# A change to a kernel

A Trainium2 kernel in Tile. Each change is traced through the code before it is run; then its result is given, and at the end why.

## The inputs

From the reference program:

~~~python
D_MODEL = 1024
BATCH = 1
SEQ = 1024
DEPTH = 1
GRID_W = 64
CTX_LEN = 256
HEAD_DIM = 64
A_HEADS = 8
A_KV_HEADS = 2
A_GROUPS = A_HEADS // A_KV_HEADS
B_HEADS = 8
B_KV_HEADS = 2
B_GROUPS = B_HEADS // B_KV_HEADS
WINDOW = 128
BLOCK = 128
ROPE_THETA = 10000.0
D_FF = 2816
CONV_WIDTH = 3
LN_EPS = 1e-5
QK_EPS = 1e-6
N_MOD = 6
DEEPNORM_ALPHA = (2.0 * DEPTH) ** 0.25
DEEPNORM_BETA = (8.0 * DEPTH) ** -0.25
OFF_QA = 0
OFF_KA = OFF_QA + A_HEADS * HEAD_DIM
OFF_VA = OFF_KA + A_KV_HEADS * HEAD_DIM
OFF_QB = OFF_VA + A_KV_HEADS * HEAD_DIM
OFF_KB = OFF_QB + B_HEADS * HEAD_DIM
OFF_VB = OFF_KB + B_KV_HEADS * HEAD_DIM
OFF_GA = OFF_VB + B_KV_HEADS * HEAD_DIM
OFF_GB = OFF_GA + D_MODEL
IN_COLS = OFF_GB + D_MODEL
kernel_name = "hybrid_window_axial_gqa_convffn_dit_layer"
_drawn_inputs = setup_inputs
def setup_inputs(seed: int = 0) -> dict:
    key = jax.random.key(seed)
    ks = jax.random.split(key, 24)
    f32 = jnp.float32
    def normal(k, shape, scale):
        return jax.random.normal(k, shape, f32) * scale
    L = DEPTH
    return {
        "x": normal(ks[0], (BATCH, SEQ, D_MODEL), 1.0),
        "c": normal(ks[1], (BATCH, D_MODEL), 1.0),
        "ctx": normal(ks[2], (BATCH, CTX_LEN, D_MODEL), 1.0),
        "c_ctx": normal(ks[3], (D_MODEL,), 1.0),
        "w_mod": normal(ks[4], (L, D_MODEL, N_MOD * D_MODEL), 0.5 * D_MODEL ** -0.5),
        "b_mod": normal(ks[5], (L, N_MOD * D_MODEL), 0.02),
        "w_in": normal(ks[6], (L, D_MODEL, IN_COLS), D_MODEL ** -0.5),
        "b_in": normal(ks[7], (L, IN_COLS), 0.02),
        "attn_sink": normal(ks[8], (L, A_HEADS), 0.5),
        "q_norm_g": 1.0 + normal(ks[9], (L, HEAD_DIM), 0.05),
        "k_norm_g": 1.0 + normal(ks[10], (L, HEAD_DIM), 0.05),
        "w_branch_a": normal(ks[11], (L, A_HEADS * HEAD_DIM, D_MODEL), (A_HEADS * HEAD_DIM) ** -0.5),
        "w_branch_b": normal(ks[12], (L, B_HEADS * HEAD_DIM, D_MODEL), (B_HEADS * HEAD_DIM) ** -0.5),
        "w_out": normal(ks[13], (L, D_MODEL, D_MODEL), DEEPNORM_BETA * D_MODEL ** -0.5),
        "ln1_g": 1.0 + normal(ks[14], (L, D_MODEL), 0.05),
        "ln1_b": normal(ks[15], (L, D_MODEL), 0.02),
        "w_up": normal(ks[16], (L, D_MODEL, 2 * D_FF), D_MODEL ** -0.5),
        "conv_w": normal(ks[17], (L, CONV_WIDTH, 2 * D_FF), CONV_WIDTH ** -0.5),
        "conv_b": normal(ks[18], (L, 2 * D_FF), 0.02),
        "w_down": normal(ks[19], (L, D_FF, D_MODEL), DEEPNORM_BETA * D_FF ** -0.5),
        "ln2_g": 1.0 + normal(ks[20], (L, D_MODEL), 0.05),
        "ln2_b": normal(ks[21], (L, D_MODEL), 0.02),
    }
def setup_inputs(seed=0):
    import zlib
    import numpy as np
    out = dict(_drawn_inputs(seed))
    spreads = {}
    factors = {'ctx': 8.0,
     'c_ctx': 4.175,
     'b_mod': 6.204,
     'b_in': 8.0,
     'attn_sink': 8.0,
     'q_norm_g': 8.0,
     'k_norm_g': 8.0,
     'w_branch_a': 3.036,
     'ln1_b': 2.857,
     'conv_b': 8.0,
     'ln2_b': 2.756}
    for name, (base, spread) in spreads.items():
        noise = np.random.default_rng([zlib.crc32(name.encode()), seed]).standard_normal(out[name].shape)
        drawn = base * np.exp(spread * noise) if base else spread * noise
        out[name] = jnp.asarray(drawn.astype(out[name].dtype))
    for name, factor in factors.items():
        out[name] = (out[name] * factor).astype(out[name].dtype)
    return out
~~~

## The kernel

This version passes the check below. Parts that the changes do not touch are left out, as marked.

~~~python
from contextlib import ExitStack
import concourse.bass as bass
import concourse.tile as tile
from concourse import mybir
from concourse._compat import with_exitstack
F32 = mybir.dt.float32
R32 = mybir.dt.float32r
AF = mybir.ActivationFunctionType
ALU = mybir.AluOpType
AX = mybir.AxisListType
P = 128
D = 1024
T = 1024
NC = 256
KT = 8
NT = 8
HD = 64
NK = T + NC
FF = 2816
NF = FF // P
GRID = 64
LN_EPS = 1e-5
QK_EPS = 1e-6
ALPHA = 2.0 ** 0.25
HALF = 512
POOL_LO = (), (2, 5, 8)
PLAG = 1
VL = 1
NXT = 17
LAG = 3, 3
FILL_END = 26
XPOS = 2
SPAN = 0.8, 1.0
SPLIT_F = 4
LN1_D = 3500.0, 4500.0, 1500.0, 500.0
LN2_D = 2500.0, 5000.0, 1500.0, 700.0
LN2_S = slice(0, 512), slice(512, 768), slice(768, 1024)
YD = 5000.0, 2200.0
PH = 1, 1
GAP = 1
GLE = "vector", "vector", "vector", "vector"
LN1_S = slice(0, 512), slice(512, 768), slice(768, 1024)
VOFF = 0.0
UHE = "scalar", "scalar"
ULE = "gpsimd", "vector"
WDL = "vector"
GL = "vector"
VSPAN = 1.0
VSC = 0, 1
@with_exitstack
def layer_kernel(
    ctx: ExitStack,
    tc: tile.TileContext,
    xT, ctxT, c_row, cc_row, wmodT, bmod, w_kv, w_qa, w_qb, w_g, b_kv, b_qa, b_qb, b_g,
    sink, qg, kg, w_a, w_b, w_out, ln1, ln2, w_up, conv, convb, w_dn,
    rope_c, rope_s, ident_in, mask_in, out,
):
    nc = tc.nc
    PSUM = bass.MemoryType.PSUM
    def split(src, hi, lo, hi_eng, lo_eng):
        if hi_eng is nc.scalar:
            nc.scalar.copy(hi, src)
        elif hi_eng is nc.gpsimd:
            nc.gpsimd.tensor_scalar(out=hi, in0=src, scalar1=1.0, scalar2=0.0, op0=ALU.mult, op1=ALU.add)
        else:
            hi_eng.tensor_copy(hi, src)
        lo_eng.tensor_tensor(out=lo, in0=src, in1=hi.bitcast(F32), op=ALU.subtract)
    def mm3(ps, a, b, start, stop):
        nc.tensor.matmul(ps, a[0], b[0], start=start, stop=False)
        nc.tensor.matmul(ps, a[0], b[1], start=False, stop=False)
        nc.tensor.matmul(ps, a[1], b[0], start=False, stop=stop)
    const = ctx.enter_context(tc.tile_pool(name="const", bufs=1, side="left"))
    def ctile(shape, dt, name):
        return const.tile(shape, dt, tag=name, name=name)
    ident = ctile([P, P], F32, "ident")
# ... lines 76 to 91 left out
    mhalf = ctile([P, 8], F32, "mhalf")
# ... lines 93 to 95 left out
    hp = tc.alloc_tile_pool(name="hp", bufs=1, side="left", reuse_waits="tile")
    hfree = list(range(19))
    hslot = {}
    def ht(name, shape=(P, T), dt=F32):
        hslot[name] = n = hfree.pop(0)
        return hp.tile(list(shape), dt, tag=f"H{n}", name=name, bufs=1)
    def hput(*names):
        for n in names:
            hfree.append(hslot.pop(n))
    ph1 = tc.alloc_tile_pool(name="ph1", bufs=1, side="right", reuse_waits="tile")
    ps1 = tc.alloc_tile_pool(name="ps1", bufs=8, space=PSUM, reuse_waits="tile")
    def acc_tile(name, dt=F32):
        return ps1.tile([P, 512], dt, tag="acc", name=name)
    ropec = ph1.tile([P, NT, HD], F32, tag="ropec", name="ropec")
    ropes = ph1.tile([P, NT, HD], F32, tag="ropes", name="ropes")
    gcol = ph1.tile([P, 2, HD], F32, tag="gcol", name="gcol")
    def pw(name, shape=(P, 512), dt=F32):
        return ph1.tile(list(shape), dt, tag="pw", name=name, bufs=6)
    def raw(name):
        return ph1.tile([P, 512], F32, tag="raw", name=name, bufs=3)
    def wsplit(wr, nm, le="vector"):
        wh = ph1.tile([P, 512], R32, tag="wp", name=f"wh{nm}", bufs=8)
        wl = ph1.tile([P, 512], R32, tag="wp", name=f"wl{nm}", bufs=8)
        split(wr, wh, wl, nc.scalar, getattr(nc, le))
        return wh, wl
    def bias_tile(src, nm):
        b = ph1.tile([P, 512], F32, tag="bias", name=nm, bufs=2)
        nc.sync.dma_start(b, src.partition_broadcast(P))
        return b
    hTp = tc.alloc_tile_pool(name="hTp", bufs=1, side="right", reuse_waits="tile")
# ... lines 126 to 132 left out
    Q = {}
    acc = [acc_tile(f"q1acc{t}") for t in range(NT)]
    for k in range(KT):
# ... lines 136 to 147 left out
        for j in (0, 1):
            col = j * 8 + k
            junk = ph1.tile([P, D], mybir.dt.bfloat16, tag="junk", name=f"junk{j}_{k}")
# ... lines 151 to 154 left out
        nc.scalar.activation(x, x, AF.Identity, bias=modc[:, k:k + 1], scale=modc[:, 8 + k:9 + k])
        hh = hTp.tile([P, T], R32, tag="hT", name=f"hh{k}", bufs=16)
        hl = hTp.tile([P, T], R32, tag="hT", name=f"hl{k}", bufs=16)
# ... lines 158 to 183 left out
    def bc(ap, H):
        return ap.unsqueeze(1).to_broadcast([P, H, HD])
    def rope(eng, dst, src, H, cs, sn, nm, t1=None, t2=None):
        if t1 is None:
            t1, t2 = pw(f"rt1{nm}"), pw(f"rt2{nm}")
        eng.tensor_tensor(out=t1.rearrange("p (h d) -> p h d", d=HD), in0=src.rearrange("p (h d) -> p h d", d=HD),
                          in1=bc(cs, H), op=ALU.mult)
        sv = src.rearrange("p (h r a f) -> p h r a f", r=2, a=2, f=16)
        tv = t2.rearrange("p (h r a f) -> p h r a f", r=2, a=2, f=16)
        sg = sn.rearrange("p (r a f) -> p r a f", r=2, a=2)
        for a in (0, 1):
            eng.tensor_tensor(out=tv[:, :, :, a, :], in0=sv[:, :, :, 1 - a, :],
                              in1=sg[:, :, a, :].unsqueeze(1).to_broadcast([P, H, 2, 16]), op=ALU.mult)
        eng.tensor_tensor(out=dst, in0=t1, in1=t2, op=ALU.add)
    def gfold(dst, gi, t, eng):
        eng.tensor_tensor(out=dst[:, 0], in0=ropec[:, t], in1=gcol[:, gi], op=ALU.mult)
        sv = ropes[:, t].rearrange("p (r a f) -> p r a f", r=2, a=2)
        gv = gcol[:, gi].rearrange("p (r a f) -> p r a f", r=2, a=2)
        dv = dst[:, 1].rearrange("p (r a f) -> p r a f", r=2, a=2)
        for a in (0, 1):
            eng.tensor_tensor(out=dv[:, :, a, :], in0=sv[:, :, a, :], in1=gv[:, :, 1 - a, :], op=ALU.mult)
    def rms_scale(x3, H, nm, sq):
        nc.scalar.activation(sq.rearrange("p (h d) -> p h d", d=HD), x3, AF.Square)
        ss = ph1.tile([P, 8], F32, tag="ss", name=f"ss{nm}", bufs=4)[:, 0:H]
        nc.vector.tensor_reduce(out=ss, in_=sq.rearrange("p (h d) -> p h d", d=HD), axis=AX.X, op=ALU.add)
        nc.vector.tensor_scalar(out=ss, in0=ss, scalar1=1.0 / HD, scalar2=QK_EPS, op0=ALU.mult, op1=ALU.add)
        nc.gpsimd.tensor_tensor(out=ss, in0=ss, in1=mhalf[:, 0:H], op=ALU.pow)
        return ss
    def rms_apply(x3, H, ss):
        nc.vector.tensor_tensor(out=x3, in0=x3, in1=ss.unsqueeze(2).to_broadcast([P, H, HD]), op=ALU.mult)
    def q_evac(br, t, acc, bias):
        if t % 2 == 0:
            Q[br, t] = ht(f"Q{br}_{t}", (P, 2, 512))
        qq = Q[br, t - t % 2]
        q = qq[:, t % 2]
        if br == 0:
            nc.vector.scalar_tensor_tensor(out=q, in0=acc, scalar=0.125, in1=bias, op0=ALU.mult, op1=ALU.add)
        else:
            nc.vector.tensor_tensor(out=q, in0=acc, in1=bias, op=ALU.add)
    def qtile(br, t):
        return Q[br, t - t % 2][:, t % 2]
    def qpost(br, t):
# ... lines 226 to 228 left out
            def r0():
                rope(nc.gpsimd if t % 3 == 2 else nc.vector, q, q, 8, ropec[:, t], ropes[:, t], f"q0_{t}")
            return [r0]
        st = {}
        def s1():
            st["tb"] = ph1.tile([P, 2, HD], F32, tag="tb", name=f"tbq{t}", bufs=4)
            gfold(st["tb"], 0, t, nc.gpsimd)
            st["ss"] = rms_scale(q3, 8, f"q{t}", pw(f"sqq{t}"))
        def s2():
            rms_apply(q3, 8, st["ss"])
            tb = st["tb"]
            rope(nc.gpsimd if t % 3 == 2 else nc.vector, q, q, 8, tb[:, 0], tb[:, 1], f"q1_{t}")
# ... lines 241 to 245 left out
    KL = [ht(f"KL{h}", dt=R32) for h in range(4)]
    KC = ht("KC", (P, 4, NC), R32)
    VT = [ht(f"VT{t}", (P, 2, 4, P), R32) for t in range(5)]
    bias_kv = bias_tile(b_kv, "bias_kv")
    def kv_post(t, kv):
        st = {}
        kb = kv[:, 128:256].rearrange("p (h d) -> p h d", d=HD)
        def s1():
            vt = VT[t // 2][:, t % 2]
            v3 = kv[:, 256:512].rearrange("p (h d) -> p h d", d=HD)
            nc.scalar.copy(vt[:, :, 0:HD], v3)
            tp = pw(f"ktp{t}")
            st["tp"] = tp = [tp[:, n * P:(n + 1) * P] for n in range(4)]
            st["ss"] = rms_scale(kb, 2, f"k{t}", tp[3])
            if t < NT:
                st["tb"] = ph1.tile([P, 2, HD], F32, tag="tb", name=f"tbk{t}", bufs=4)
                gfold(st["tb"], 1, t, nc.vector)
                rope(nc.vector, kv[:, 0:128], kv[:, 0:128], 2, ropec[:, t], ropes[:, t], f"ka{t}", tp[0], tp[1])
            nc.gpsimd.tensor_tensor(out=vt[:, :, HD:P], in0=v3, in1=vt[:, :, 0:HD].bitcast(F32), op=ALU.subtract)
        def s2():
            rms_apply(kb, 2, st["ss"])
            tp = st["tp"]
            if t < NT:
                tb = st["tb"]
                rope(nc.vector, kv[:, 128:256], kv[:, 128:256], 2, tb[:, 0], tb[:, 1], f"kb{t}", tp[2], tp[3])
            else:
                nc.gpsimd.tensor_tensor(out=kb, in0=kb, in1=bc(gcol[:, 1], 2), op=ALU.mult)
            st["ks"] = ks = pw(f"ks{t}", (P, 4, P), R32)
            k3 = kv[:, 0:256].rearrange("p (h d) -> p h d", d=HD)
            split(k3, ks[:, :, 0:HD], ks[:, :, HD:P], nc.vector, nc.vector)
        def s3():
            ks = st["ks"]
            tr = acc_tile(f"ktr{t}", R32).rearrange("p (h q) -> p h q", h=4)
            for h in range(4):
                nc.tensor.transpose(tr[:, h], ks[:, h], identr)
            if t < NT:
                for h in range(4):
                    nc.scalar.copy(KL[h][:, t * P:(t + 1) * P], tr[:, h])
            else:
                nc.scalar.copy(KC[:, :, (t - NT) * P:(t - NT + 1) * P], tr)
# ... lines 286 to 289 left out
    def prefetch(gi, k):
        nm, src, tiles = groups[gi]
        wr = raw(f"w{nm}{k}")
        nc.sync.dma_start(wr, src[k])
        c = None
        if NT in tiles:
            cx = ph1.tile([P, NC], F32, tag="cx", name=f"cx{k}", bufs=2)
            nc.sync.dma_start(cx, ctxT[k])
            nc.scalar.activation(cx, cx, AF.Identity, bias=modx[:, k:k + 1], scale=modx[:, 8 + k:9 + k])
            c = [ph1.tile([P, NC], R32, tag="ch", name=f"c{a}{k}", bufs=4) for a in "hl"]
            split(cx, *c, nc.vector, nc.vector)
        ready[gi, k] = wsplit(wr, f"{nm}{k}", GLE[gi]), c
# ... lines 302 to 305 left out
    def side_step():
        run = flight + queue[:1]
        del queue[:1]
        flight.clear()
        for t in run:
            t.pop(0)()
            if t:
                flight.append(t)
    order = [(gi, k) for gi in range(4) for k in range(KT)]
    prefetch(0, 0)
    for n, (gi, k) in enumerate(order):
        nm, src, tiles = groups[gi]
# ... lines 318 to 330 left out
        if k == KT - 1:
            for t in tiles:
                if gi < 2:
                    kv = ph1.tile([P, 512], F32, tag="kv", name=f"kv{t}", bufs=6)
                    nc.vector.tensor_tensor(out=kv, in0=acc[t], in1=bias_kv, op=ALU.add)
                    queue.append(kv_post(t, kv))
                else:
                    q_evac(0, t, acc[t], bias_qa)
                    queue.append(qpost(0, t))
        elif n % PH[1] < PH[0]:
            side_step()
    while queue or flight:
        side_step()
    hTp.release()
    ph1.release()
    ps1.release()
    opool = tc.alloc_tile_pool(name="opool", bufs=1, side="right", reuse_waits="tile")
    O = {}
    def otile(br, hf, hl, g):
        key = br, hf, hl, g
        if key not in O:
            O[key] = opool.tile([P, 2, HALF], R32, tag="O", name="O%d%d%d%d" % key, bufs=12)
        return O[key]
    att = tc.alloc_tile_pool(name="att", bufs=1, side="right", reuse_waits="tile")
    ps2 = tc.alloc_tile_pool(name="ps2", bufs=1, space=PSUM, reuse_waits="tile")
    dpool = ctx.enter_context(tc.tile_pool(name="dpool", bufs=1, space=bass.MemoryType.DRAM))
    maskr = att.tile([P, 2, P], R32, tag="mask", name="maskr")
    mtmp = att.tile([P, 2, P], F32, tag="ot", name="mtmp")
    nc.sync.dma_start(mtmp.rearrange("p a b -> p (a b)"), mask_in)
    nc.vector.tensor_copy(maskr, mtmp)
    def pt_tile(name, dt=F32):
        return ps2.tile([P, 512], dt, tag="pt", name=name, bufs=3)
    def s_tile(name):
        return ps2.tile([P, T], F32, tag="s", name=name, bufs=2)
    def p_tile(name):
        return att.tile([P, T], F32, tag="p", name=name, bufs=8)
    def small(name, shape):
        return att.tile(list(shape), F32, tag=name.split("_")[0], name=name,
                        bufs=4)
    class Unit:
        def __init__(self, br, i, g):
            self.br, self.i, self.g = br, i, g
            self.id = f"{br}_{i}_{g}"
            if br == 1:
                self.k0, self.w, self.nc_ = 0, T, 2
                self.kt = list(range(10))
            else:
                w = [j for j in (i - 1, i, i + 1) if 0 <= j < NT]
                self.k0, self.w, self.nc_ = w[0] * P, len(w) * P, 1
                self.kt = w + [8, 9]
            self.pc = {}
        def qprep(self):
            nm = self.id
            q3 = qtile(self.br, self.i)[:, self.g * 256:(self.g + 1) * 256].rearrange("p (h d) -> p h d", d=HD)
            qs = att.tile([P, 4, P], R32, tag="qs", name=f"qs{nm}", bufs=1)
# ... lines 386 to 389 left out
            q1 = att.tile([P, 512], R32, tag="q1", name=f"q1{nm}", bufs=2)
            q2 = att.tile([P, 512], R32, tag="q2", name=f"q2{nm}", bufs=2)
# ... lines 392 to 394 left out
            self.q = q1, q2
        def qk(self, o, h, ks, stop=True):
            hs = slice(h * P, (h + 1) * P)
            nc.tensor.matmul(o, self.q[0][:, hs], ks, start=True, stop=False)
            nc.tensor.matmul(o, self.q[1][:, hs], ks, start=False, stop=stop)
        def begin(self):
            self.nm = small(f"nm_{self.id}", (P, 4))
            self.nml = small(f"nml_{self.id}", (P, 4))
            self.sm = small(f"sm_{self.id}", (P, 4))
            self.other = negsink[:, self.g * 4:self.g * 4 + 4]
        def soft(self, s, p, h, nm, sm):
            nc.scalar.activation(p, s, AF.Exp, bias=nm[:, h:h + 1], accum_out=sm[:, h:h + 1])
# ... lines 407 to 432 left out
        def cxp(self):
            kh = self.br * 2 + self.g
            s = s_tile(f"s{self.id}_x")
            for h in range(4):
                self.qk(s[:, h * NC:(h + 1) * NC], h, KC[:, kh])
            self.other = small(f"nmc_{self.id}", (P, 4))
            self.smc = small(f"smc_{self.id}", (P, 4))
            nc.vector.reduce_max(self.other, s.rearrange("p (a b) -> p a b", a=4), axis=AX.X, negate=True)
            p = p_tile(f"p{self.id}_x")
            for h in range(4):
                self.pc[h, 1] = p[:, h * NC:(h + 1) * NC]
                self.soft(s[:, h * NC:(h + 1) * NC], self.pc[h, 1], h, self.other, self.smc)
        def norm(self):
# ... lines 446 to 460 left out
            dn = dpool.tile([4, P], F32, tag="dn", name=f"dn{self.id}", bufs=4)
            nc.sync.dma_start(dn.rearrange("h q -> q h"), self.sm)
            self.rb = att.tile([P, 2, P], F32, tag="rb", name=f"rb{self.id}", bufs=2)
# ... lines 464 to 466 left out
        def score_steps(self):
            steps = [lambda h=h: self.lat(h) for h in range(4)]
            if self.br:
                steps.insert(0, self.cxp)
            return [self.begin] + steps + [self.norm]
        def pslice(self, h, n):
            if self.br and n >= NT:
                return self.pc[h, 1][:, (n - NT) * P:(n - NT + 1) * P]
            return self.pc[h, 0][:, n * P:(n + 1) * P]
        def value_steps(self):
# ... lines 477 to 479 left out
            def tr_step(n):
# ... lines 481 to 483 left out
                hi = att.tile([P, 512], R32, tag="pth", name=f"pth{nm}_{n}", bufs=4)
                lo = att.tile([P, 512], R32, tag="ptl", name=f"ptl{nm}_{n}", bufs=4)
                pooled = n in POOL_LO[self.br]
                if pooled:
                    rw = att.tile([P, 512], F32, tag="ptr", name=f"prw{nm}_{n}", bufs=2)
# ... lines 489 to 495 left out
            def av_step(n):
                first = self.left == len(kt)
                self.left -= 1
                if first:
                    self.av = ps2.tile([P, 512], F32, tag="av", name=f"av{nm}")
                hi, lo = parts.pop(n)
                v = VT[kt[n] // 2][:, kt[n] % 2, vh]
                nc.tensor.matmul(self.av, v, hi, start=first, stop=False)
                nc.tensor.matmul(self.av, v, lo, start=False, stop=self.left == 0)
            def out_step():
                av = self.av
                up = att.tile([HD, 512], F32, tag="up", name=f"up{nm}", bufs=1)
                nc.scalar.copy(up, av[HD:P])
                ot = att.tile([P, 2, P], F32, tag="ot", name=f"ot{nm}", bufs=1)
                for h in range(2):
                    nc.vector.tensor_tensor(out=ot[h * HD:(h + 1) * HD],
                                            in0=av[0:HD].rearrange("p (a b q) -> p a b q", b=2, q=P)[:, :, h],
                                            in1=up.rearrange("p (a b q) -> p a b q", b=2, q=P)[:, :, h], op=ALU.add)
                nc.gpsimd.tensor_tensor(out=ot, in0=ot, in1=self.rb, op=ALU.mult)
                hf = self.i // 4
                qs = slice((self.i % 4) * P, (self.i % 4 + 1) * P)
                split(ot, otile(self.br, hf, 0, self.g)[:, :, qs], otile(self.br, hf, 1, self.g)[:, :, qs],
                      nc.gpsimd, nc.gpsimd)
            def step(n):
                pooled = tr_step(n)
                clk[0] += 1
                avq.append((self, n, clk[0] + LAG[self.br] + (PLAG if pooled else 0)))
                av_issue()
# ... lines 524 to 527 left out
    clk = [0]
    def av_issue(flush=False):
        while avq:
            u = avq[0][0]
            c = [e for e in avq if e[0] is u and (flush or e[2] <= clk[0])]
            if not c:
                return
            e = min(c, key=lambda e: e[2])
            avq.remove(e)
            u.av_step(e[1])
            if u.left == 0:
                u.out_step()
    bT = {}
    def branch_steps(br, wsrc, halves, wpool, engs):
        steps = []
        w = {}
        def ld(f2, key):
            r = wpool.tile([P, 8, P], F32, tag="wraw", name=f"rwb{br}_{key}", bufs=1)
            nc.sync.dma_start(r, wsrc[f2])
            h = wpool.tile([P, 8, P], R32, tag="whl", name=f"hwb{br}_{key}", bufs=2)
            l = wpool.tile([P, 8, P], R32, tag="whl", name=f"lwb{br}_{key}", bufs=2)
            split(r, h, l, *engs)
            w[f2] = h, l
        def grp(f, hf, mk):
            if (br, f) not in bT:
                bT[br, f] = ht(f"bT{br}_{f}")
            wh, wl = w[f // 2]
            ps = mk(f"b{br}_{f}_{hf}")
            for j in range(4):
                k = (f % 2) * 4 + j
                a = O[br, hf, 0, j // 2][:, j % 2], O[br, hf, 1, j // 2][:, j % 2]
                mm3(ps, (wh[:, k], wl[:, k]), a, j == 0, j == 3)
            nc.scalar.copy(bT[br, f][:, hf * HALF:(hf + 1) * HALF], ps)
        for f2 in range(4):
            steps.append(lambda f2=f2: ld(f2, f"{f2}_{halves[0]}"))
            for f in (2 * f2, 2 * f2 + 1):
                for hf in halves:
                    steps.append(lambda f=f, hf=hf: grp(f, hf, pt_tile))
        return steps
    def done(br, i, g):
        if g and i % 2:
            hput(f"Q{br}_{i - 1}")
        if g and i == NT - 1:
            hput(f"KL{br * 2}", f"KL{br * 2 + 1}")
# ... lines 572 to 577 left out
    for u in range(nu + 1):
        vs = []
        while vq and (vq[0] <= u - VL or vq[0] >= 16 or u >= 17):
            vs += units[vq.pop(0)].value_steps()
        ss = []
        if u < nu:
            ss = units[u].score_steps()
            if u + 2 < nu:
                ss.append(units[u + 2].qprep)
        if u == 18:
            fill += branch_steps(0, w_a, (0, 1), att, (nc.gpsimd, nc.gpsimd))
        nf = 0
        if u >= 18:
            nf = -(-len(fill) // (FILL_END - u)) if u < FILL_END else len(fill)
        fs = [fill.pop(0) for _ in range(nf)]
        tot = max(len(vs), len(ss), 1)
        seq = []
        for lst, of, sp in ((ss, 0.0, SPAN[u >= 17]), (vs, VOFF, VSPAN), (fs, 0.0, 1.0)):
            for n, st_ in enumerate(lst):
                seq.append((of + sp * (n + 0.5) / len(lst), st_))
        for _, st_ in sorted(seq, key=lambda e: e[0]):
            st_()
        if u < nu:
            vq.append(u)
            done(units[u].br, units[u].i, units[u].g)
    av_issue(True)
    hput("KC", *[f"VT{t}" for t in range(5)])
    for st_ in branch_steps(1, w_b, (0, 1), att, (nc.scalar, nc.vector)):
        st_()
    ps2.release()
    att.release()
    post = tc.alloc_tile_pool(name="post", bufs=1, side="left", reuse_waits="tile")
    ps3 = tc.alloc_tile_pool(name="ps3", bufs=1, space=PSUM, reuse_waits="tile")
    opool.release()
    za = tc.alloc_tile_pool(name="za", bufs=1, side="right", reuse_waits="tile")
    def ta(name, dt=F32):
        return za.tile([P, T], dt, tag="A", name=name, bufs=8)
    def tz(name, dt=F32):
        return za.tile([P, T], dt, tag="Z", name=name, bufs=8)
    def tm(name, dt=F32, w=T):
        return post.tile([P, w], dt, tag="m", name=name, bufs=4)
    def big(name):
        return ps3.tile([P, T], F32, tag="big", name=name, bufs=3)
    def sml(name, w=512):
        return ps3.tile([P, w], F32, tag="sml", name=name, bufs=2)
    def weight(src, nm, n, tag="w", he=None, le=None, bufs=4, rtag="raw", rbufs=2):
        r = post.tile([P, n, P], F32, tag=rtag, name=f"r{nm}", bufs=rbufs)
        nc.sync.dma_start(r, src)
        h = post.tile([P, n, P], R32, tag=tag, name=f"h{nm}", bufs=bufs)
        l = post.tile([P, n, P], R32, tag=tag, name=f"l{nm}", bufs=bufs)
        split(r, h, l, he or nc.gpsimd, le or nc.gpsimd)
        return h, l
    def hsl(hf):
        return slice(hf * HALF, (hf + 1) * HALF)
    def gemm(ps, w, a, n, halves=(0, 1), hook=None):
        for k in range(n):
            for hf in halves:
                s = hsl(hf)
                mm3(ps[:, s], (w[0][:, k], w[1][:, k]), (a[k][0][:, s], a[k][1][:, s]), k == 0, k == n - 1)
                if hook:
                    hook()
    hg = []
    for k in range(KT):
        x = tm(f"xg{k}")
        nc.sync.dma_start(x, xT[k])
        nc.scalar.activation(x, x, AF.Identity, bias=modc[:, k:k + 1], scale=modc[:, 8 + k:9 + k])
        mk = tz if k < 4 else ta
        h, l = mk(f"gh{k}", R32), mk(f"gl{k}", R32)
        split(x, h, l, nc.vector, nc.vector)
        hg.append((h, l))
    csb = tm("csb")
    nc.sync.dma_start(csb, c_row.partition_broadcast(P))
    nc.scalar.activation(csb, csb, AF.Silu)
    late = list(range(16, 48))
    def mods(n):
        for _ in range(min(n, len(late))):
            col = late.pop(0)
            w = tm(f"wml{col}")
            nc.sync.dma_start(w, wmodT[col])
            nc.vector.tensor_tensor_reduce(out=w, in0=w, in1=csb, scale=1.0, scalar=bmc[:, col:col + 1],
                                           op0=ALU.mult, op1=ALU.add, accum_out=modc[:, col:col + 1])
    mrg = []
    for f in range(KT):
        gw = [(weight(w_g[br * 8 + f], f"wg{br}_{f}", 8), big(f"g{br}_{f}")) for br in (0, 1)]
        if f == 0:
            for k in range(KT):
                for w, ps in gw:
                    for hf in (0, 1):
                        mm3(ps[:, hsl(hf)], (w[0][:, k], w[1][:, k]), (hg[k][0][:, hsl(hf)], hg[k][1][:, hsl(hf)]),
                            k == 0, k == KT - 1)
        for br, (w, ps) in enumerate(gw):
            if f:
                gemm(ps, w, hg, 8)
            sg = tm(f"sg{br}_{f}")
            nc.scalar.activation(sg, ps, AF.Sigmoid, bias=bgc[:, br * 8 + f:br * 8 + f + 1])
            nc.vector.tensor_tensor(out=bT[br, f], in0=bT[br, f], in1=sg, op=ALU.mult)
        m = bT[0, f]
        nc.vector.tensor_tensor(out=m, in0=m, in1=bT[1, f], op=ALU.add)
        mh, ml = ht(f"mh{f}", dt=R32), ht(f"ml{f}", dt=R32)
        split(m, mh, ml, nc.vector, nc.vector)
        hput(f"bT0_{f}", f"bT1_{f}")
# ... lines 679 to 685 left out
    def tiny(name):
        return post.tile([P, 8], F32, tag="tiny", name=name, bufs=6)
    def bcast_row(cols, n, nm):
        dg = tm(f"dg{nm}", w=HALF).rearrange("p (a b) -> p a b", b=P)
        nc.vector.tensor_tensor(out=dg[:, 0:n], in0=ident.unsqueeze(1).to_broadcast([P, n, P]),
                                in1=cols.unsqueeze(2).to_broadcast([P, n, P]), op=ALU.mult)
        ps = sml(f"bc{nm}")
        nc.tensor.matmul(ps[:, 0:n * P], onesf, dg[:, 0:n].rearrange("p a b -> p (a b)"), start=True, stop=True)
        return ps[:, 0:n * P]
    sqs = []
    def ln_flush():
        while sqs:
            sqs.pop(0)()
    def ln_add(zf, zs, zq, s, first, nm, qe, se):
        w = s.stop - s.start
        ln_flush()
        if first:
            nc.scalar.activation(zq[:, s], zf[:, s], AF.Square)
            nc.gpsimd.tensor_scalar(out=zs[:, s], in0=zf[:, s], scalar1=1.0, scalar2=0.0, op0=ALU.mult, op1=ALU.add)
            return
        q = tm(f"sq{nm}", w=w)
        nc.scalar.activation(q, zf[:, s], AF.Square)
        se.tensor_tensor(out=zs[:, s], in0=zs[:, s], in1=zf[:, s], op=ALU.add)
        sqs.append(lambda: qe.tensor_tensor(out=zq[:, s], in0=zq[:, s], in1=q, op=ALU.add))
    pend = []
    clock = [0.0]
    def tick(n):
        clock[0] += n
        while pend and clock[0] >= pend[0][0]:
            d, fn = pend.pop(0)
            clock[0] -= d
            fn()
        if not pend:
            clock[0] = 0.0
    def drain(keep=0):
        while len(pend) > keep:
            pend.pop(0)[1]()
            clock[0] = 0.0
    def ln_steps(z, zs, zq, s, nm, emit, first, gap, gap2, each):
        w = s.stop - s.start
        n = w // P
        mv, m2, rs, mr = (tiny(f"{a}{nm}") for a in ("mv", "m2", "rs", "mr"))
        bcs = []
        def stats():
            ln_flush()
            st = sml(f"st{nm}")
            for t in range(n):
                ts = slice(s.start + t * P, s.start + (t + 1) * P)
                nc.tensor.matmul(st[:, t:t + 1], zs[:, ts], onec, start=True, stop=True)
                nc.tensor.matmul(st[:, n + t:n + t + 1], zq[:, ts], onec, start=True, stop=True)
            nc.vector.tensor_scalar(out=mv[:, 0:2 * n], in0=st[:, 0:2 * n], scalar1=1.0 / D, scalar2=None,
                                    op0=ALU.mult)
            nc.vector.tensor_tensor(out=m2[:, 0:n], in0=mv[:, 0:n], in1=mv[:, 0:n], op=ALU.mult)
            nc.vector.scalar_tensor_tensor(out=rs[:, 0:n], in0=mv[:, n:2 * n], scalar=LN_EPS, in1=m2[:, 0:n],
                                           op0=ALU.add, op1=ALU.subtract)
            nc.gpsimd.tensor_tensor(out=rs[:, 0:n], in0=rs[:, 0:n], in1=mhalf[:, 0:n], op=ALU.pow)
            nc.vector.tensor_tensor(out=mr[:, 0:n], in0=mv[:, 0:n], in1=rs[:, 0:n], op=ALU.mult)
        def cast():
            for a, c in (("r", rs), ("m", mr)):
                o = post.tile([P, HALF], F32, tag="mrs", name=f"{a}b{nm}", bufs=2)[:, 0:w]
                nc.scalar.copy(o, bcast_row(c[:, 0:n], n, f"{a}{nm}"))
                bcs.append(o)
        def apply(f):
            zf = z[f][:, s]
            nc.vector.tensor_tensor(out=zf, in0=zf, in1=bcs[0], op=ALU.mult)
            e = nc.gpsimd if f % 2 else nc.vector
            e.tensor_tensor(out=zf, in0=zf, in1=bcs[1], op=ALU.subtract)
            emit(f, s)
        return [(first, stats), (gap, cast)] + [(gap2 if f == 0 else each, lambda f=f: apply(f)) for f in range(KT)]
    z = [None] * KT
    zs, zq = tm("zs1"), tm("zq1")
    full = slice(0, T)
    wts = {}
    def wout_start(f):
        wts[f] = weight(w_out[f], f"wo{f}", 8, tag="w" if f < SPLIT_F + 2 else "wd", he=nc.scalar, le=nc.vector)
        z[f] = tz(f"z{f}")
        nc.sync.dma_start(z[f], xT[f])
        nc.gpsimd.tensor_scalar(out=z[f], in0=z[f], scalar1=ALPHA, scalar2=0.0, op0=ALU.mult, op1=ALU.add)
    def wout_z(f, s, ps):
        nc.vector.scalar_tensor_tensor(out=z[f][:, s], in0=ps, scalar=modc[:, 16 + f:17 + f], in1=z[f][:, s],
                                       op0=ALU.mult, op1=ALU.add)
        ln_add(z[f], zs, zq, s, f == 0, f"a{f}_{s.start}", nc.vector if f >= SPLIT_F else nc.gpsimd, nc.gpsimd)
    for f in range(SPLIT_F):
        wout_start(f)
        ps = big(f"y{f}")
# ... lines 771 to 775 left out
    def emit1(f, s):
        w = s.stop - s.start
        if s.start == 0:
            h2n.append((ht(f"h2h{f}", dt=R32), ht(f"h2l{f}", dt=R32)))
        t = tm(f"h2t{f}_{s.start}", w=w)
        nc.scalar.activation(t, z[f][:, s], AF.Identity, bias=lnx[:, 8 + f:9 + f], scale=lnx[:, f:f + 1])
        split(t, h2n[f][0][:, s], h2n[f][1][:, s], nc.vector, nc.vector if f % 2 else nc.gpsimd)
    def mm_ticked(o, w, a, s, n=KT):
        for k in range(n):
            mm3(o, (w[0][:, k], w[1][:, k]), (a[k][0][:, s], a[k][1][:, s]), k == 0, k == n - 1)
            tick((s.stop - s.start) / 0.8)
    hput(*[f"m{a}{f}" for f in range(KT) for a in "hl"])
    for si, s in enumerate(LN1_S):
# ... lines 789 to 797 left out
    def up_start(j, gv, tag="w"):
        if (j, gv) not in ups:
            w = weight(w_up[2 * j + gv], f"wu{gv}_{j}", 8, tag=tag, he=getattr(nc, UHE[gv]), le=getattr(nc, ULE[gv]))
            ups[j, gv] = big(f"u{gv}_{j}"), w, set()
        return ups[j, gv]
    def up_mm(j, gv, slices):
        ps, w, done = up_start(j, gv)
        for s in slices:
            if s.start not in done:
                mm_ticked(ps[:, s], w, h2n, s)
                done.add(s.start)
    def zscale(f):
        if f % 2:
            nc.gpsimd.tensor_scalar(out=z[f], in0=z[f], scalar1=lnx[:, 16 + f:17 + f],
                                    scalar2=lnx[:, 24 + f:25 + f], op0=ALU.mult, op1=ALU.add)
        else:
            nc.scalar.activation(z[f], z[f], AF.Identity, bias=lnx[:, 24 + f:25 + f], scale=lnx[:, 16 + f:17 + f])
# ... lines 815 to 832 left out
    def wd_load(j, tag):
        wdn[j] = weight(w_dn[j], f"wd{j}", 8, tag=tag, he=nc.scalar, le=getattr(nc, WDL), rtag="rawd", rbufs=1)
    def y_mm(ps, f, js, s, start, stop):
        for n, j in enumerate(js):
            mm3(ps, (wdn[j][0][:, f], wdn[j][1][:, f]), (gts[j][0][:, s], gts[j][1][:, s]), start and n == 0,
                stop and n == len(js) - 1)
    def accum(f, s, ps):
        nc.vector.scalar_tensor_tensor(out=z[f][:, s], in0=ps, scalar=modc[:, 40 + f:41 + f], in1=z[f][:, s],
                                       op0=ALU.mult, op1=ALU.add)
    def chunk(f, hf, js):
        ps = sml(f"y{js[0]}_{f}_{hf}")
        y_mm(ps, f, js, hsl(hf), True, True)
        accum(f, hsl(hf), ps)
    for j, gv in ((0, 0), (0, 1), (1, 0)):
        up_start(j, gv, "wd" if j else "w")
    for si, s in enumerate(LN1_S):
# ... lines 849 to 867 left out
    zs2, zq2 = tm("zs2"), tm("zq2")
    def emit2(f, s):
        w = s.stop - s.start
        t = ht(f"of{f}_{s.start}", (P, w))
        hput(f"of{f}_{s.start}")
        nc.scalar.activation(t, z[f][:, s], AF.Identity, bias=ln2c[:, 8 + f:9 + f], scale=ln2c[:, f:f + 1])
        nc.sync.dma_start(out[f][:, s], t)
    js = list(range(NF - 4, NF))
    hput(*[f"h2{a}{f}" for f in range(KT) for a in "hl"])
    ps3.release()
    ps4 = tc.alloc_tile_pool(name="ps4", bufs=1, space=PSUM, reuse_waits="tile")
    def sml(name, w=512):
        return ps4.tile([P, w], F32, tag="sml", name=name, bufs=8)
    for si, s in enumerate(LN2_S):
        w = s.stop - s.start
        for f in range(KT):
            o = sml(f"yl{f}_{s.start}")[:, 0:w]
            y_mm(o, f, js, s, True, True)
            accum(f, s, o)
            ln_add(z[f], zs2, zq2, s, f == 0, f"b{f}_{s.start}", nc.vector, nc.gpsimd)
            tick(len(js) * w / 0.8)
        pend += ln_steps(z, zs2, zq2, s, f"b{si}", emit2, *LN2_D)
    drain()
    ps4.release()
    za.release()
    post.release()
    hp.release()
def _arrange(i):
    import numpy as np
    def A(a):
        return np.ascontiguousarray(a)
    x = np.asarray(i["x"])[0]
    ctx = np.asarray(i["ctx"])[0]
    w_mod = np.asarray(i["w_mod"])[0]
    w_in = np.asarray(i["w_in"])[0]
    b_in = np.asarray(i["b_in"])[0]
    w_up = np.asarray(i["w_up"])[0]
    w_dn = np.asarray(i["w_down"])[0]
# ... lines 906 to 908 left out
    def col(v):
        return np.asarray(v).reshape(-1, P).T
    def tiles(w):
        k, n = w.shape
        return w.reshape(k // P, P, n // P, P).transpose(2, 1, 0, 3)
    def pair(w):
        t = tiles(w)
        return t.reshape(4, 2, P, 4, P).transpose(0, 2, 1, 3, 4).reshape(4, P, 8, P)
# ... lines 917 to 928 left out
    big = np.float32(-(2.0 ** 100))
    mask = np.concatenate([np.where(ki >= qi, np.float32(0), big), np.where(ki <= qi, np.float32(0), big)], 1)
    a = dict(
# ... lines 932 to 940 left out
        w_g=A(tiles(w_in[:, 1536:])),
# ... lines 942 to 945 left out
        sink=A(np.asarray(i["attn_sink"])[0]),
        qg=A(np.asarray(i["q_norm_g"])[0]),
        kg=A(np.asarray(i["k_norm_g"])[0]),
        w_a=A(pair(np.asarray(i["w_branch_a"])[0])),
        w_b=A(pair(np.asarray(i["w_branch_b"])[0])),
        w_out=A(tiles(np.asarray(i["w_out"])[0])),
        ln1=A(np.concatenate([col(np.asarray(i["ln1_g"])[0]), col(np.asarray(i["ln1_b"])[0])], 1)),
        ln2=A(np.concatenate([col(np.asarray(i["ln2_g"])[0]), col(np.asarray(i["ln2_b"])[0])], 1)),
        w_up=A(up),
        conv=A(cw.reshape(3, 2 * NF, P).transpose(2, 1, 0)),
        convb=A(col(np.asarray(i["conv_b"])[0])),
        w_dn=A(dn),
        rope_c=A(cs.reshape(NT, P, HD).transpose(1, 0, 2)),
        rope_s=A(sn.reshape(NT, P, HD).transpose(1, 0, 2)),
        ident_in=np.eye(P, dtype=np.float32),
        mask_in=A(mask),
    )
    return a
def kernel(**inputs):
    import numpy as _np
    import concourse.bacc as _bacc
    import concourse.tile as _tile
    from concourse import mybir as _mybir
    from concourse.bass_utils import run_bass_kernel_spmd as _run
    nc = _bacc.Bacc("TRN2", target_bir_lowering=False, num_devices=1)
    arrays, args = {}, {}
    for name, a in _arrange(inputs).items():
        arrays[f"in_{name}_dram"] = a
        args[name] = nc.dram_tensor(f"in_{name}_dram", a.shape, _mybir.dt.from_np(a.dtype), kind="ExternalInput").ap()
    out = nc.dram_tensor("out_0_dram", (KT, P, T), _mybir.dt.float32, kind="ExternalOutput").ap()
    with _tile.TileContext(nc) as tc:
        layer_kernel(tc, out=out, **args)
    r = _run(nc, [arrays], core_ids=[0])
    got = _np.asarray(r.results[0]["out_0_dram"])
    return _np.ascontiguousarray(got.reshape(D, T).T).reshape(1, T, D)
~~~

## The check

Each version is built for the chip and then run in the instruction-level simulator with its race detector on. The run must end, and the outputs must be finite and agree with the reference within bounds. A version can fail by a data race, a semaphore race, a deadlock, NaN or inf, wrong values, a read of memory that it has not written, or a refusal by the build. The simulator fills memory that was never written with NaN and refuses most reads of bytes that still belong to an earlier tile. Tile gives a tile its slot at its first write; tiles of one tag take their slots in the order in which the code first writes them, while other ready work may be reordered; a deadlock over slots is found when the kernel is built. The race detector takes semaphore waits and drains, with what follows from them, as order. Queue order serves between TensorE's matmuls and transposes, except in the row-tile case below; on another engine it does not order a compute instruction's write after an earlier compute instruction's read, whatever the distance. It also counts as data races, when nothing orders them, two engines on one PSUM bank and 32-partition quadrant, reads included; two matmuls from different row tiles of one tiling mode into one bank and quadrant; and two Pool instructions in which different Q7 cores both read or both write the same 16 partitions, the cores being counted from each operand's start partition. A wait on an engine's compute instruction covers its earlier compute instructions. Most reads of SBUF or PSUM bytes last written under another tensor's name are refused, padding included.

## Change 1, to the kernel above

~~~diff
--- before.py
+++ after.py
@@ -32,11 +32,14 @@
 XPOS = 2
 SPAN = 0.8, 1.0
 SPLIT_F = 4
-LN1_D = 3500.0, 4500.0, 1500.0, 500.0
+LN1_D = 3500.0, 3000.0, 1000.0, 700.0
 LN2_D = 2500.0, 5000.0, 1500.0, 700.0
 LN2_S = slice(0, 512), slice(512, 768), slice(768, 1024)
 YD = 5000.0, 2200.0
 PH = 1, 1
+YE = 4
+PSO = 6, 7, 0, 1, 2, 3, 4, 5
+LN2_P = 2, 1
 GAP = 1
 GLE = "vector", "vector", "vector", "vector"
 LN1_S = slice(0, 512), slice(512, 768), slice(768, 1024)
@@ -52,7 +55,7 @@
     ctx: ExitStack,
     tc: tile.TileContext,
     xT, ctxT, c_row, cc_row, wmodT, bmod, w_kv, w_qa, w_qb, w_g, b_kv, b_qa, b_qb, b_g,
-    sink, qg, kg, w_a, w_b, w_out, ln1, ln2, w_up, conv, convb, w_dn,
+    sink, qg, kg, w_a, w_b, w_out, ln1, ln2, ln2_row, w_up, conv, convb, w_dn,
     rope_c, rope_s, ident_in, mask_in, out,
 ):
     nc = tc.nc
@@ -344,7 +347,7 @@
     hTp.release()
     ph1.release()
     ps1.release()
-    opool = tc.alloc_tile_pool(name="opool", bufs=1, side="right", reuse_waits="tile")
+    opool = tc.alloc_tile_pool(name="opool", bufs=1, side="left", reuse_waits="tile")
     O = {}
     def otile(br, hf, hl, g):
         key = br, hf, hl, g
@@ -538,7 +541,7 @@
             if u.left == 0:
                 u.out_step()
     bT = {}
-    def branch_steps(br, wsrc, halves, wpool, engs):
+    def branch_steps(br, wsrc, halves, wpool, engs, f2s=range(4)):
         steps = []
         w = {}
         def ld(f2, key):
@@ -558,7 +561,7 @@
                 a = O[br, hf, 0, j // 2][:, j % 2], O[br, hf, 1, j // 2][:, j % 2]
                 mm3(ps, (wh[:, k], wl[:, k]), a, j == 0, j == 3)
             nc.scalar.copy(bT[br, f][:, hf * HALF:(hf + 1) * HALF], ps)
-        for f2 in range(4):
+        for f2 in f2s:
             steps.append(lambda f2=f2: ld(f2, f"{f2}_{halves[0]}"))
             for f in (2 * f2, 2 * f2 + 1):
                 for hf in halves:
@@ -584,6 +587,9 @@
             ss = units[u].score_steps()
             if u + 2 < nu:
                 ss.append(units[u + 2].qprep)
+        if u == 31:
+            first = branch_steps(1, w_b, (0, 1), att, (nc.gpsimd, nc.gpsimd), (0,))
+            first[0]()
         if u == 18:
             fill += branch_steps(0, w_a, (0, 1), att, (nc.gpsimd, nc.gpsimd))
         nf = 0
@@ -602,14 +608,13 @@
             done(units[u].br, units[u].i, units[u].g)
     av_issue(True)
     hput("KC", *[f"VT{t}" for t in range(5)])
-    for st_ in branch_steps(1, w_b, (0, 1), att, (nc.scalar, nc.vector)):
+    for st_ in first[1:]:
         st_()
     ps2.release()
     att.release()
-    post = tc.alloc_tile_pool(name="post", bufs=1, side="left", reuse_waits="tile")
+    za = tc.alloc_tile_pool(name="za", bufs=1, side="right", reuse_waits="tile")
+    wq = tc.alloc_tile_pool(name="wq", bufs=1, side="right", reuse_waits="tile")
     ps3 = tc.alloc_tile_pool(name="ps3", bufs=1, space=PSUM, reuse_waits="tile")
-    opool.release()
-    za = tc.alloc_tile_pool(name="za", bufs=1, side="right", reuse_waits="tile")
     def ta(name, dt=F32):
         return za.tile([P, T], dt, tag="A", name=name, bufs=8)
     def tz(name, dt=F32):
@@ -621,30 +626,53 @@
     def sml(name, w=512):
         return ps3.tile([P, w], F32, tag="sml", name=name, bufs=2)
     def weight(src, nm, n, tag="w", he=None, le=None, bufs=4, rtag="raw", rbufs=2):
-        r = post.tile([P, n, P], F32, tag=rtag, name=f"r{nm}", bufs=rbufs)
+        if rtag:
+            r = post.tile([P, n, P], F32, tag=rtag, name=f"r{nm}", bufs=rbufs)
+        else:
+            r = ht(f"r{nm}", (P, n, P))
+            hput(f"r{nm}")
         nc.sync.dma_start(r, src)
-        h = post.tile([P, n, P], R32, tag=tag, name=f"h{nm}", bufs=bufs)
-        l = post.tile([P, n, P], R32, tag=tag, name=f"l{nm}", bufs=bufs)
+        pool = wq if tag == "w" else post
+        h = pool.tile([P, n, P], R32, tag=tag, name=f"h{nm}", bufs=bufs)
+        l = pool.tile([P, n, P], R32, tag=tag, name=f"l{nm}", bufs=bufs)
         split(r, h, l, he or nc.gpsimd, le or nc.gpsimd)
         return h, l
     def hsl(hf):
         return slice(hf * HALF, (hf + 1) * HALF)
-    def gemm(ps, w, a, n, halves=(0, 1), hook=None):
+    def gemm(ps, w, a, n, halves=(0, 1)):
         for k in range(n):
             for hf in halves:
                 s = hsl(hf)
                 mm3(ps[:, s], (w[0][:, k], w[1][:, k]), (a[k][0][:, s], a[k][1][:, s]), k == 0, k == n - 1)
-                if hook:
-                    hook()
     hg = []
-    for k in range(KT):
-        x = tm(f"xg{k}")
+    def hgate(k):
+        x = ht(f"xg{k}")
+        hput(f"xg{k}")
         nc.sync.dma_start(x, xT[k])
         nc.scalar.activation(x, x, AF.Identity, bias=modc[:, k:k + 1], scale=modc[:, 8 + k:9 + k])
         mk = tz if k < 4 else ta
         h, l = mk(f"gh{k}", R32), mk(f"gl{k}", R32)
         split(x, h, l, nc.vector, nc.vector)
         hg.append((h, l))
+    wb = {f2: weight(w_b[f2], f"wb{f2}", 8, he=nc.scalar, le=nc.vector, rtag=None) for f2 in (1, 2)}
+    for f in range(2, KT):
+        bT[1, f] = ht(f"bT1_{f}")
+        w = wb[f // 2]
+        ps = big(f"b1_{f}")
+        for j in range(4):
+            k = (f % 2) * 4 + j
+            for hf in (0, 1):
+                a = O[1, hf, 0, j // 2][:, j % 2], O[1, hf, 1, j // 2][:, j % 2]
+                mm3(ps[:, hsl(hf)], (w[0][:, k], w[1][:, k]), a, j == 0, j == 3)
+        nc.scalar.copy(bT[1, f], ps)
+        for k in range(len(hg), min(len(hg) + 2, KT)):
+            hgate(k)
+        if f == 3:
+            wb[3] = weight(w_b[3], "wb3", 8, he=nc.scalar, le=nc.vector, rtag=None)
+        if f == 5:
+            gw0 = weight(w_g[0], "wg0_0", 8, he=nc.scalar, le=nc.vector, rtag=None)
+    opool.release()
+    post = tc.alloc_tile_pool(name="post", bufs=1, side="left", reuse_waits="tile")
     csb = tm("csb")
     nc.sync.dma_start(csb, c_row.partition_broadcast(P))
     nc.scalar.activation(csb, csb, AF.Silu)
@@ -658,16 +686,10 @@
                                            op0=ALU.mult, op1=ALU.add, accum_out=modc[:, col:col + 1])
     mrg = []
     for f in range(KT):
-        gw = [(weight(w_g[br * 8 + f], f"wg{br}_{f}", 8), big(f"g{br}_{f}")) for br in (0, 1)]
-        if f == 0:
-            for k in range(KT):
-                for w, ps in gw:
-                    for hf in (0, 1):
-                        mm3(ps[:, hsl(hf)], (w[0][:, k], w[1][:, k]), (hg[k][0][:, hsl(hf)], hg[k][1][:, hsl(hf)]),
-                            k == 0, k == KT - 1)
-        for br, (w, ps) in enumerate(gw):
-            if f:
-                gemm(ps, w, hg, 8)
+        for br in (0, 1):
+            w = gw0 if f + br == 0 else weight(w_g[br * 8 + f], f"wg{br}_{f}", 8)
+            ps = big(f"g{br}_{f}")
+            gemm(ps, w, hg, 8)
             sg = tm(f"sg{br}_{f}")
             nc.scalar.activation(sg, ps, AF.Sigmoid, bias=bgc[:, br * 8 + f:br * 8 + f + 1])
             nc.vector.tensor_tensor(out=bT[br, f], in0=bT[br, f], in1=sg, op=ALU.mult)
@@ -721,7 +743,7 @@
         while len(pend) > keep:
             pend.pop(0)[1]()
             clock[0] = 0.0
-    def ln_steps(z, zs, zq, s, nm, emit, first, gap, gap2, each):
+    def ln_steps(z, zs, zq, s, nm, emit, first, gap, gap2, each, pm=2):
         w = s.stop - s.start
         n = w // P
         mv, m2, rs, mr = (tiny(f"{a}{nm}") for a in ("mv", "m2", "rs", "mr"))
@@ -748,7 +770,7 @@
         def apply(f):
             zf = z[f][:, s]
             nc.vector.tensor_tensor(out=zf, in0=zf, in1=bcs[0], op=ALU.mult)
-            e = nc.gpsimd if f % 2 else nc.vector
+            e = nc.vector if (f + 1) % pm else nc.gpsimd
             e.tensor_tensor(out=zf, in0=zf, in1=bcs[1], op=ALU.subtract)
             emit(f, s)
         return [(first, stats), (gap, cast)] + [(gap2 if f == 0 else each, lambda f=f: apply(f)) for f in range(KT)]
@@ -874,21 +896,73 @@
         nc.sync.dma_start(out[f][:, s], t)
     js = list(range(NF - 4, NF))
     hput(*[f"h2{a}{f}" for f in range(KT) for a in "hl"])
+    lnr = ht("lnr", (P, 2, HALF)), ht("lnr2", (P, 2, HALF))
+    for a in (0, 1):
+        nc.sync.dma_start(lnr[a], ln2_row[a].partition_broadcast(P))
     ps3.release()
     ps4 = tc.alloc_tile_pool(name="ps4", bufs=1, space=PSUM, reuse_waits="tile")
+    ring = list(PSO)
     def sml(name, w=512):
-        return ps4.tile([P, w], F32, tag="sml", name=name, bufs=8)
-    for si, s in enumerate(LN2_S):
+        ring.append(ring.pop(0))
+        return ps4.tile([P, w], F32, tag=f"r{ring[-1]}", name=name)
+    def y_first(f):
+        o = sml(f"yl{f}_0")
+        y_mm(o, f, js[:-1], LN2_S[0], True, False)
+        return o
+    early = {f: y_first(f) for f in range(YE)}
+    for si, s in enumerate(LN2_S[:-1]):
         w = s.stop - s.start
         for f in range(KT):
-            o = sml(f"yl{f}_{s.start}")[:, 0:w]
-            y_mm(o, f, js, s, True, True)
+            if si == 0 and f in early:
+                o = early[f]
+                y_mm(o, f, js[-1:], s, False, True)
+            else:
+                o = sml(f"yl{f}_{s.start}")[:, 0:w]
+                y_mm(o, f, js, s, True, True)
             accum(f, s, o)
             ln_add(z[f], zs2, zq2, s, f == 0, f"b{f}_{s.start}", nc.vector, nc.gpsimd)
             tick(len(js) * w / 0.8)
-        pend += ln_steps(z, zs2, zq2, s, f"b{si}", emit2, *LN2_D)
+        pend += ln_steps(z, zs2, zq2, s, f"b{si}", emit2, *LN2_D, LN2_P[si])
+    s = LN2_S[-1]
+    w = s.stop - s.start
+    nt = w // P
+    zt = []
+    bst = post.tile([P, nt, 2, 6], F32, tag="bst", name="bst")
+    mv = post.tile([P, nt, 2], F32, tag="bmv", name="bmv")
+    nm = post.tile([P, nt], F32, tag="bnm", name="bnm")
+    def tok(f):
+        if f % 4 == 0:
+            zt.append([sml(f"zt{f}_{t}") for t in range(nt)])
+        for t in range(nt):
+            nc.tensor.transpose(zt[-1][t][:, (f % 4) * P:(f % 4 + 1) * P],
+                                z[f][:, s.start + t * P:s.start + (t + 1) * P], ident)
+            if f % 4 == 3:
+                nc.vector.bn_stats(out=bst[:, t, f // 4], in_=zt[-1][t])
+    for f in range(KT):
+        o = sml(f"yl{f}_{s.start}")[:, 0:w]
+        y_mm(o, f, js, s, True, True)
+        accum(f, s, o)
+        tick(len(js) * w / 0.8)
+        if f:
+            tok(f - 1)
+    tok(KT - 1)
+    for t in range(nt):
+        nc.vector.bn_aggr(out=mv[:, t], in_=bst[:, t].rearrange("p a b -> p (a b)"))
+    nc.vector.tensor_scalar(out=mv[:, :, 1], in0=mv[:, :, 1], scalar1=LN_EPS, scalar2=None, op0=ALU.add)
+    nc.gpsimd.tensor_tensor(out=mv[:, :, 1], in0=mv[:, :, 1], in1=mhalf[:, 0:nt], op=ALU.pow)
+    nc.vector.scalar_tensor_tensor(out=nm, in0=mv[:, :, 0], scalar=-1.0, in1=mv[:, :, 1], op0=ALU.mult, op1=ALU.mult)
     drain()
+    for t in range(nt):
+        for a in (0, 1):
+            o = ht(f"ot{t}_{a}", (P, HALF))
+            nc.scalar.activation(o, zt[a][t], AF.Identity, bias=nm[:, t:t + 1], scale=mv[:, t, 1:2])
+            nc.vector.tensor_tensor(out=o, in0=o, in1=lnr[0][:, a], op=ALU.mult)
+            e = nc.gpsimd if a else nc.vector
+            e.tensor_tensor(out=o, in0=o, in1=lnr[1][:, a], op=ALU.add)
+            ts = slice(s.start + t * P, s.start + (t + 1) * P)
+            nc.sync.dma_start(out[4 * a:4 * a + 4, :, ts].rearrange("f p q -> p f q"), o.rearrange("p (f q) -> p f q", q=P))
     ps4.release()
+    wq.release()
     za.release()
     post.release()
     hp.release()
@@ -951,6 +1025,7 @@
         w_out=A(tiles(np.asarray(i["w_out"])[0])),
         ln1=A(np.concatenate([col(np.asarray(i["ln1_g"])[0]), col(np.asarray(i["ln1_b"])[0])], 1)),
         ln2=A(np.concatenate([col(np.asarray(i["ln2_g"])[0]), col(np.asarray(i["ln2_b"])[0])], 1)),
+        ln2_row=A(np.stack([np.asarray(i["ln2_g"])[0], np.asarray(i["ln2_b"])[0]])).reshape(2, 2, HALF),
         w_up=A(up),
         conv=A(cw.reshape(3, 2 * NF, P).transpose(2, 1, 0)),
         convb=A(col(np.asarray(i["conv_b"])[0])),
@@ -961,8 +1036,15 @@
         mask_in=A(mask),
     )
     return a
+def _assemble(got):
+    import numpy as np
+    got = np.asarray(got)
+    s = LN2_S[-1].start
+    r = np.empty((T, KT, P), got.dtype)
+    r[:s] = got[:, :, :s].transpose(2, 0, 1)
+    r[s:] = got[:, :, s:].reshape(KT, P, -1, P).transpose(2, 1, 0, 3).reshape(T - s, KT, P)
+    return r.reshape(1, T, D)
 def kernel(**inputs):
-    import numpy as _np
     import concourse.bacc as _bacc
     import concourse.tile as _tile
     from concourse import mybir as _mybir
@@ -976,5 +1058,4 @@
     with _tile.TileContext(nc) as tc:
         layer_kernel(tc, out=out, **args)
     r = _run(nc, [arrays], core_ids=[0])
-    got = _np.asarray(r.results[0]["out_0_dram"])
-    return _np.ascontiguousarray(got.reshape(D, T).T).reshape(1, T, D)
+    return _assemble(r.results[0]["out_0_dram"])
~~~

### Trace

1. Hunks in order.
- Constants: `LN1_D` changes. `YE`, `PSO` (8 numbers) and `LN2_P` are new.
- Signature: `ln2_row` is added.
- `opool` moves to the left side.
- `branch_steps` takes `f2s`. At `u == 31` the first w_b load is issued, and its groups run later.
- `za` and `wq` open on the right before `opool.release()`. `post` opens after it.
- `weight` takes tag "w" from `wq`, and its raw tile from an H slot when `rtag=None`.
- `hgate` replaces the gate input loop. The w_b groups f = 2..7 use `big` PSUM.
- The gate loop takes one branch at a time. `apply` picks its engine by `pm`.
- The tail gains `lnr` rows in H slots. `ps4` gets eight one-buffer tags through `ring`, with partial sums in `early`. The last 256 tokens are normalised after transposes into `zt`.
- The host gains `ln2_row` and `_assemble`.

2. Does the space still fit while `opool` and `za` are both open?
- hp is 19 x 4096 = 77824, O is 12 x 4096 = 49152, za is 16 x 4096 = 65536 and wq is 4 x 4096 = 16384. The sum is 208896 plus const.
- The attention phase holds hp and O (126976) plus the printed att tags: p 32768, pth and ptl 16384, q1 and q2 8192, whl 8192, wraw, ptr, qs, up, rb, mask and ot 16384. That is 208896, plus the `small` tags, plus the same const.
- The new peak is below one that already fits.
- In the tail, `w` only moves from post to wq, and bst, bmv and bnm add about 160 bytes. The printed tags sum to about 209250, still under the attention sum of at least 209536.

3. Are the pools released in stack order? On the left, opool goes before post opens, and post goes before hp. On the right, att goes before za opens, and wq before za. This is in order.

4. Do the H slots suffice?
- After `hput("KC", ...)`, bT0 holds 8 slots. bT1_0 and bT1_1 make 10, leaving 9 free.
- The raw tiles and xg tiles take a slot and return it at once. Their first write follows before the next `ht`.
- After f = 7, 16 slots are live and 3 free. mh and ml take two before two return. This holds.

5. Does tag "w" with four buffers block?
- wb1 and wb2 fill it. wb3 is written after the f = 2, 3 matmuls that read wb1, and gw0 after the f = 4, 5 matmuls that read wb2.
- `hgate` makes 2 pairs of tiles at each of f = 2..5, so 8 pairs exist before the first gate gemm. No reader is later than the writer that needs its slot.

6. Can the early load at u = 31 collide? The printed `FILL_END - u` is 1 at u = 25, so branch 0's loads and groups are out by then. `wraw` and `whl` have no later readers of the old tiles. Closed.

7. Does the faster `LN1_D` break an order?
- Old apply(f) came at 9500 + 500f, new at 7500 + 700f, so each comes no later. `ln_steps` is appended only after all z of a slice.
- Lines 789 to 797 and 849 to 867, which interleave these steps, are left out, so nothing further is claimed.

8. Are the new tail operands legal?
- The transposes take fp32 z and fp32 `ident` into fp32 PSUM, 128 columns each, four per bank.
- `bn_stats` reads 512 PSUM columns on VectorE. The ScalarE activation reads PSUM with `[P,1]` bias and scale. GpSimd touches only SBUF (`mv`, `mhalf`, `o`, `lnr[1]`).
- `ln2_row[a]` is (2, 512), matching `lnr[a]`. `_assemble` undoes the p-by-q layout of the last 256 tokens.

9. Does the `early` split keep its sums? f = 0..3 take rings 6, 7, 0, 1, one bank each, three js with start True and stop False, then the last j with start False. The Trainium skill's PSUM page says `first_mm` clears its bank and quadrants only. f = 4..7 take the other four banks, so no partial sum is cleared.

10. Which tag does each `sml` call get? `ring.append(ring.pop(0))` is a plain rotation of period 8 and nothing skips a live tile. Number the calls from c0, with the tag given by c mod 8.
- si = 0: c0-c3 are early and c4-c7 are f = 4..7.
- si = 1 ticks 4 x 256 / 0.8 = 1280 per f. f0 is c8 and f1 is c9. Stats at 2500 is c10. f2, f3, f4 and f5 are c11-c14. Cast at 7500 is c15 and c16. f6 is c17 and f7 is c18.
- Last slice: yl0 is c19 and yl1 is c20. tok(0) makes `zt[0]` at c21 and c22. yl2 is c23, yl3 c24, yl4 c25. Stats of slice 1 is c26. yl5 is c27. tok(4) makes `zt[1]` at c28 and c29. yl6 is c30 and yl7 is c31.

11. c29 mod 8 = 5 and c21 mod 8 = 5. So `zt[1][1]` has the tag of `zt[0][0]`, and the pool has `bufs=1`. Likewise yl6 (c30) has the tag of `zt[0][1]` (c22). Can `zt[0][0]` be released in time?
- Its readers are `bn_stats` after tok(3) and the last loop's `nc.scalar.activation(o, zt[a][t], ..., bias=nm[:, t:t + 1], scale=mv[:, t, 1:2])`.
- `nm` is one instruction over both t and reads all of `mv`, which needs `bn_aggr` of `bst[:, 1]`. That needs `bn_stats` of `zt[1][1]`, hence the transposes whose first write waits for the slot.
- The ring is closed: `zt[1][1]` waits for `zt[0][0]`, which waits for the activation, then nm, bn_aggr, and `zt[1][1]`.

12. Does this hang on the tick arithmetic? After c22 the code always calls yl2..yl7 (6) and `zt[1]` (2). That is 8 calls even with no stats or cast between them, and the seventh already returns to `zt[0][0]`'s tag. If that tile were a yl instead, z of that f still feeds the same statistics. Any leftover pend would shift the numbers but not the cycle. Reordering ready work cannot help, since neither side becomes ready.

13. Other tail places: the of tiles rotate over 17 H slots, 16 are used, and the ot tiles then take one unused slot and three of slice 0. No second cycle arises there.

14. Weighing: pools, slots, weights and operands close on the printed lines. The bank rotation of step 11 fails on every schedule and is met while slots are assigned, before any value exists. The forecast is a deadlock over the `ps4` slots, found at the build.

Verdict before the run: it deadlocks (chance of passing: 4 in 100).

### Result

The version deadlocked.

~~~text
DeadlockException: Deadlock detected!
Tile zt4_1_14265 (needed by I-14267, InstMatmult from kernel.py::937) is waiting for a slot of tag 'r3' of pool 'ps4' (bufs=1); all of that tag's slots are held by zt0_0_14175.
Tile yl6_768_14268 (needed by I-14269, InstMatmult from kernel.py::72) is waiting for a slot of tag 'r4' of pool 'ps4' (bufs=1); all of that tag's slots are held by zt0_1_14176.
If the tiles on a line above must be live at the same time, raise bufs= for their tag or give some of them another tag.
  line 1058, in kernel: with _tile.TileContext(nc) as tc:
~~~

## Why change 1 failed

Another version passed the same check. Against the failing version (the hunks that bear on the fault; 2 others are left out):

~~~diff
--- before.py
+++ after.py
@@ -902,11 +907,15 @@
     ps3.release()
     ps4 = tc.alloc_tile_pool(name="ps4", bufs=1, space=PSUM, reuse_waits="tile")
     ring = list(PSO)
-    def sml(name, w=512):
-        ring.append(ring.pop(0))
-        return ps4.tile([P, w], F32, tag=f"r{ring[-1]}", name=name)
+    def sml(name, w=512, keep=False):
+        n = ring.pop(0)
+        if not keep:
+            ring.append(n)
+        return ps4.tile([P, w], F32, tag=f"r{n}", name=name)
+    for n in range(8):
+        ps4.tile([P, 512], F32, tag=f"r{n}", name=f"r{n}")
     def y_first(f):
-        o = sml(f"yl{f}_0")
+        o = sml(f"yl{f}_0")[:, LN2_S[0]]
         y_mm(o, f, js[:-1], LN2_S[0], True, False)
         return o
     early = {f: y_first(f) for f in range(YE)}
@@ -932,7 +941,7 @@
     nm = post.tile([P, nt], F32, tag="bnm", name="bnm")
     def tok(f):
         if f % 4 == 0:
-            zt.append([sml(f"zt{f}_{t}") for t in range(nt)])
+            zt.append([sml(f"zt{f}_{t}", keep=True) for t in range(nt)])
         for t in range(nt):
             nc.tensor.transpose(zt[-1][t][:, (f % 4) * P:(f % 4 + 1) * P],
                                 z[f][:, s.start + t * P:s.start + (t + 1) * P], ident)
~~~

`sml` rotates eight one-buffer tags with `ring.append(ring.pop(0))` and never skips a tile still in use. Counting calls from 0 in the order of `PSO`, zt0_0 is call 21 (r3) and zt0_1 is call 22 (r4). The next six calls are yl2, yl3, yl4, the stats of slice 1, yl5 and zt4_0. Call 29 is then zt4_1, again r3, and call 30 is yl6, again r4. These are exactly the two pairs in the message.

zt0_0 is last read by `nc.scalar.activation(o, zt[a][t], ...)`. That needs `nm` and `mv`, which need `bn_aggr` over both t, which needs `bn_stats` of zt4_1. zt4_1 cannot take its slot until zt0_0 is released, so the wait is circular. yl6 waits for zt0_1 in the same way, and z[6] feeds the same statistics.

The deciding rule, that a tag with `bufs=1` holds one live tile, is in the message and the code. The repair's `keep=True` in `tok`, with `if not keep: ring.append(n)`, takes each zt bank out of the rotation. Six banks remain after the first pair and four after the second. That cures the cycle rather than hiding it.

On a chip. The build stops while the instructions are being ordered, so no program exists and nothing reaches a chip.

The trace in hindsight. Steps 10 and 11 decided it: recounting the ticks (1280 per f in slice 1 and in the last slice) gives the same calls, with 21 and 29 on r3 and 22 and 30 on r4, as the message prints. Step 12 holds too: the seventh call after 22 returns to zt0_0's tag even without the stats call. Step 7 stopped at left-out lines. The result itself settles the slot cycle. The later pass of a version that keeps the pool moves, the H-slot raw tiles, the `early` partial sums and the `bn_stats` tail supports the closings of steps 2 to 9.

To carry over. When one-buffer PSUM tags are handed out by a fixed rotation and some tiles must live until a statistic over all of them is ready, count the calls from each such tile's first write to its last read, and check that none of them returns to its tag.
